# A change to a kernel

A Trainium2 kernel in raw Bass. Each change is traced through the code before it is run; then its result is given, and at the end why.

## The inputs

From the reference program:

~~~python
D_MODEL = 1024
BATCH = 1
SEQ = 128
DEPTH = 2
DEC_BATCH = 1
DEC_SEQ = 512
PAST_LEN = 128
GRID_W = 64
HEAD_DIM = 64
H_A = 4
H_B = 8
H_C = 8
KV_C = 2
NA_KH = 8
NA_KW = 16
ROPE_THETA = 10000.0
N_EXPERTS = 16
N_GROUPS = 4
EXPERTS_PER_GROUP = N_EXPERTS // N_GROUPS
TOP_K = 2
D_EXPERT = 256
Q_BLOCK = 128
N_BRANCH = 3
BRANCH_W = H_B * HEAD_DIM
LN_EPS = 1e-5
RMS_EPS = 1e-6
IN_SPLITS = (2 * H_A * HEAD_DIM, 2 * H_A * HEAD_DIM, H_A * 2 * HEAD_DIM,
             H_B * HEAD_DIM, H_B * HEAD_DIM, H_B * HEAD_DIM,
             H_C * HEAD_DIM, KV_C * HEAD_DIM, KV_C * HEAD_DIM)
V_PIECES = (2, 5, 8)
kernel_name = 'hybrid_diffusion_parallel_mixer_step'
~~~

The reference program's inputs, by name, type and shape:

~~~text
x_prompt: float32 [1, 128, 1024]
x_sample: float32 [1, 512, 1024]
c: float32 [1, 1024]
cache_a_k: float32 [1, 2, 128, 2, 4, 64]
cache_a_v: float32 [1, 2, 128, 4, 128]
cache_b_k: float32 [1, 2, 128, 8, 64]
cache_b_v: float32 [1, 2, 128, 8, 64]
cache_c_k: float32 [1, 2, 128, 2, 64]
cache_c_v: float32 [1, 2, 128, 2, 64]
c_ctx: float32 [1024]
w_mod: float32 [2, 1024, 6144]
b_mod: float32 [2, 6144]
w_in: float32 [2, 1024, 3840]
w_gate: float32 [2, 1024, 3072]
b_gate: float32 [2, 3072]
lam: float32 [2, 4, 64]
a_subln: float32 [2, 128]
rpb: float32 [2, 8, 15, 31]
c_qnorm: float32 [2, 64]
c_knorm: float32 [2, 64]
w_br: float32 [2, 3, 512, 1024]
w_o: float32 [2, 1024, 1024]
ln_g: float32 [2, 2, 1024]
ln_b: float32 [2, 2, 1024]
w_router: float32 [1024, 16]
router_bias: float32 [16]
moe_w1: float32 [2, 16, 1024, 256]
moe_w3: float32 [2, 16, 1024, 256]
moe_w2: float32 [2, 16, 256, 1024]
~~~

## The kernel

This version passes the check below. Parts that the changes do not touch are left out, as marked.

~~~python
import math
import numpy as np
import concourse.bass as bass
from concourse import mybir
from contextlib import ExitStack
D = 1024
KB = D // 128
DEPTH = 2
LAT = 4
NT = LAT + 1
CTX = LAT
TOK = NT * 128
LTOK = LAT * 128
HD = 64
NE = 16
DE = 256
GRID_W, ROWS, NA_KW = 64, 8, 16
GW = GRID_W // LAT
LN_EPS, RMS_EPS = 1e-5, 1e-6
ALPHA = (2.0 * DEPTH) ** 0.25
SLOTS = 6
ITEMS = 17
SLOT_COUNT = ITEMS + 1
TAIL_FILL = (0, 0, 8)
FILL = (
    ((4, 6, 0),) + 16 * ((0, 4, 3),) + ((0, 6, 0),),
    ((4, 6, 0),) + 16 * ((0, 4, 3),) + ((0, 6, 0),),
    ((0, 4, 0),) + 8 * ((0, 3, 4), (0, 3, 3)) + ((0, 4, 0),),
)
PIECE = 2048
FAR = -1e30
MOD_FIRST, MOD_LATER = (0, 1, 2, 3), (4, 5, 6, 7, 8, 9, 10, 11)
CHUNKS = {0: (0, 1, 2), 1: (3, 4, 5), 2: (6, 7)}
CHUNK_TYPE = ("q", "k", "v", "q", "k", "v", "q", "kv")
def piece_order():
    order = []
    for br in range(3):
        for c in CHUNKS[br]:
            order += [("mod", MOD_LATER[c], 0), ("mod", MOD_LATER[c], 1)]
            order += [("in", c, 0)] + [("in", c, 1)] * (c < 7)
        order += [("gate", br, q) for q in range(4)]
        order += [("br", br, mg) for mg in range(2)]
    order += [("o", n, h) for n in range(2) for h in range(2)]
    for e in range(NE):
        order += [("w1", e), ("w3", e), ("w2", e)]
    return order
BLOCKS = TOK // 128
EXTRA = (2 * TOK - 1) // 128
MOD_PIECES = [("mod", cg, hf) for cg in MOD_FIRST for hf in range(2)]
PIECES = piece_order()
WALL = MOD_PIECES + PIECES
NM, NP = len(MOD_PIECES), len(PIECES)
AHEAD = 2
POOL_GATES, POOL_OFFSETS = 2, NT - 2
OPEN_AT = NT + 2 - len(MOD_FIRST)
PIECES += [("w1", NE), ("w3", NE), ("w2", NE)]
NB = NE + 1
MOE0 = WALL.index(("w1", 0))
def loads_by(i):
    return i // SLOTS + (i % SLOTS >= AHEAD)
def key_tiles(br, r):
    return list(range(max(r - 1, 0), min(r + 2, LAT))) if br == 1 else list(range(LAT))
def values_at(br, r):
    tiles = key_tiles(br, r)
    return [5] + tiles if br == 1 and r % 2 == 1 else tiles + [5]
def lat(i):
    return divmod(i - 1, 4)
def chunks(br, i):
    if i == 0:
        return 1 if br == 0 else 2
    return (1, 2, 3)[br]
def unit_done(i):
    return i // 4 if i % 4 == 0 else None
def build_kernel(nc, A, OUT):
    f32, bf16, u32, i32 = mybir.dt.float32, mybir.dt.bfloat16, mybir.dt.uint32, mybir.dt.int32
    ALU, ACT, AX = mybir.AluOpType, mybir.ActivationFunctionType, mybir.AxisListType
    ctx = ExitStack()
    def sb(name, shape):
        return ctx.enter_context(nc.sbuf_tensor(name, shape, f32))
    sems = []
    def sem(name):
        s = ctx.enter_context(nc.semaphore(name))
        sems.append(s)
        return s
    with ctx:
        ring = sb("ring", [128, SLOTS, PIECE])
        hT = sb("hT", [128, KB, TOK])
        zT = sb("zT", [128, KB, TOK])
        ident = sb("ident", [128, 128])
        sel = sb("sel", [128, 2])
        cosT = sb("cosT", [128, LAT, HD])
        sinT = sb("sinT", [128, LAT, HD])
        mask = sb("mask", [128, LAT, 3 * GW])
        cs = sb("cs", [128, KB, 32])
        half = sb("half", [128, 16])
        wr = sb("wr", [128, KB, NE])
        rbias = sb("rbias", [128, NE])
        eidx = sb("eidx", [128, NE])
        par = sb("par", [128, 48 + 24 + 128 + 64 + 64 + 256 + 2])
        bmod, bgate = par[:, 0:48], par[:, 48:72]
        subln, qnw, knw = par[:, 72:200], par[:, 200:264], par[:, 264:328]
        lam, laminit = par[:, 328:584], par[:, 584:586]
        nlam = sb("nlam", [128, 1])
        modcol = sb("modcol", [128, 48, 2])
        gsm = sb("gsm", [128, 2, 512])
        lt = ctx.enter_context(nc.sbuf_tensor("lt", [128, 128], bf16))
        ones = ctx.enter_context(nc.sbuf_tensor("ones", [128, 128], bf16))
        tokid = ctx.enter_context(nc.sbuf_tensor("tokid", [128, NT, 2], bf16))
        selbf = ctx.enter_context(nc.sbuf_tensor("selbf", [128, NT, NE], bf16))
        iota1 = sb("iota1", [128, 128])
        ebase = sb("ebase", [128, 2, NE])
        idx = ctx.enter_context(nc.sbuf_tensor("idx", [128, NE + 1], u32))
        yrow = ctx.enter_context(nc.sbuf_tensor("yrow", [128, 2, NT], u32))
        ovi = ctx.enter_context(nc.sbuf_tensor("ovi", [128, EXTRA + 1], i32))
        small_i = sb("small_i", [128, 2])
        nmax = sb("nmax", [128, 16])
        rsum = sb("rsum", [128, 16])
        rinv = sb("rinv", [128, 32])
        cmax, csum, cinv = sb("cmax", [128, 8]), sb("csum", [128, 8]), sb("cinv", [128, 8])
        cratio = sb("cratio", [128, 4])
        ratio = sb("ratio", [128, 2])
        small = sb("small", [128, 64])
        R = sb("R", [128, 26112])
        def area(start, size):
            return R[:, start:start + size]
        QT = area(0, 2560).rearrange("p (b t) -> p b t", b=4)
        KT = area(2560, 3072).rearrange("p (s t) -> p s t", s=4)
        V = area(5632, 3072).rearrange("p (t e) -> p t e", t=6)
        P = area(8704, 2560).rearrange("p (s a k) -> p s a k", s=2, a=2)
        oT = area(11264, 2560).rearrange("p (b t) -> p b t", b=4)
        PT = area(13824, 1280).rearrange("p (a k) -> p a k", a=2)
        modraw = area(14336, 512)
        MB = area(15104, 3072).rearrange("p (s k) -> p s k", s=2)
        WB = area(18176, 768).rearrange("p (s r u) -> p s r u", s=2, r=ROWS)
        SG = area(18944, 5120).rearrange("p (m t) -> p m t", m=KB)
        tok = area(24064, 1024).rearrange("p (s k) -> p s k", s=2)
        tmpA, tmpB = area(25088, 512), area(25600, 512)
        x = area(0, 5120).rearrange("p (t n) -> p t n", t=NT)
        rows = area(5120, 6144).rearrange("p (a n) -> p a n", a=6)
        rowsB = area(18944, 2048).rearrange("p (a n) -> p a n", a=2)
        SH = area(15872, 2048).rearrange("p (v n) -> p v n", v=2)
        SC = area(24064, 2048).rearrange("p (v n) -> p v n", v=2)
        G1 = area(13824, 2048).rearrange("p (v n) -> p v n", v=2)
# ... lines 144 to 149 left out
        ovq = area(12960, 6 * 64).rearrange("p (a c) -> p a c", a=6)
        ovt = area(13824, 2 * EXTRA * 64).rearrange("p (a j c) -> p a j c", a=2, j=EXTRA)
        G2 = area(15872, 2048).rearrange("p (v n) -> p v n", v=2)
        zf = zT[:].rearrange("p k t -> p (k t)")
        xg = zf[:, 0:3072].rearrange("p (s n) -> p s n", s=3)
        xgT = zf[:, 3072:5120].rearrange("p (s k t) -> p s k t", s=2, k=KB)
        ysb = area(18944, 2048).rearrange("p (s n) -> p s n", s=2)
        he = area(23040, 512).rearrange("p (s m t) -> p s m t", s=2, m=2)
        sig = area(23552, 256).rearrange("p (m t) -> p m t", m=2)
        hot = area(23808, 640).bitcast(bf16).rearrange("p (s t n) -> p s t n", s=2, t=NT)
        Y1 = zf.rearrange("p (t n) -> p t n", t=NT)
        Y2 = area(20480, 5120).rearrange("p (t n) -> p t n", t=NT)
        ps = ctx.enter_context(nc.psum_tensor("ps", [128, 8, 512], f32))
        def flat(bank, n):
            return ps[:, bank:bank + 2, :].rearrange("p b n -> p (b n)")[:, 0:n]
        sg = [zT[:], SG, SG]
        score_all = ps[:, 0:4, :].rearrange("p b n -> p (b n)")
        pair_score = score_all[:, 0:1792].rearrange("p (a n) -> p a n", a=2)[:, :, 0:640]
        bank_score = score_all.rearrange("p (a n) -> p a n", a=2)[:, :, 0:512]
        y_init = ctx.enter_context(nc.semaphore("output_rows_filled"))
        full = [sem(f"piece_loaded_{s}") for s in range(SLOTS)]
        freed = sem("pieces_used")
        consts_in, cs_in, sel_in = sem("constants_loaded"), sem("conditions_loaded"), sem("selector_loaded")
        par_in = sem("layer_parameters_loaded")
        cache_k_in, cache_v_in = sem("cache_k_loaded"), sem("cache_v_loaded")
        bias_in = sem("bias_loaded")
        x_in, rows_in = sem("x_loaded"), sem("rows_loaded")
        x_out, new_k_out, new_v_out = sem("x_stored"), sem("new_k_stored"), sem("new_v_stored")
        pe_mod, pe_ext = sem("mod_rows_summed"), sem("mod_columns_summed")
        pe_xT, pe_acc, pe_tp = sem("x_transposed"), sem("projected"), sem("qk_transposed")
        pe_first = sem("first_keys_scored")
        pe_score, pe_pt, pe_pv = sem("scores_ready"), sem("probs_transposed"), sem("values_mixed")
        pe_at = sem("diff_out_transposed")
        pe_gate, pe_br, pe_y = sem("gate_ready"), sem("branch_ready"), sem("y_ready")
        pe_rt, pe_h, pe_e = sem("router_ready"), sem("hidden_ready"), sem("expert_ready")
        v_chain = sem("dve_chain")
        a_mod, a_hT, a_copy, a_qk = sem("mod_rows_kept"), sem("hT_ready"), sem("unit_copied"), sem("qk_kept")
        a_exp, a_pt, a_oT, a_sg = sem("exp_ready"), sem("probsT_kept"), sem("diff_oT_kept"), sem("sigmoid_ready")
        a_rt, a_esg = sem("router_sigmoid"), sem("expert_sigmoid")
        a_gs, mrow_out = sem("mod_rows_summed_kept"), sem("mod_rows_stored")
        g_in, g2_in = sem("modulation_rows_loaded"), sem("second_gate_loaded")
        h_out, y_out = [sem("expert_inputs_stored_0"), sem("expert_inputs_stored_1")], [sem("expert_outputs_stored_0"), sem("expert_outputs_stored_1")]
        xg_in = [sem(f"tokens_gathered_{s}") for s in range(3)]
        yt_in = [sem(f"outputs_gathered_{t}") for t in range(NT)]
        a_xg, a_y, a_ln = sem("expert_input_kept"), sem("expert_output_kept"), sem("x_scaled")
        a_w, pe_rank, pe_idx, pe_xg = sem("first_output_weighed"), sem("ranks_counted"), sem("slots_filled"), sem("tokens_transposed")
        v_h2, v_rt, v_hot, v_idx, v_nmr = sem("h2_ready"), sem("chosen_ready"), sem("slot_onehot_ready"), sem("slot_tokens_ready"), sem("mean_ready")
        v_yrow, v_ov = sem("output_rows_ready"), sem("extra_blocks_ready")
        v_mod, v_unit, v_bias, v_max = sem("mod_columns_ready"), sem("unit_normed"), sem("scores_moved"), sem("max_ready")
        v_rinv, v_prow, v_oev, v_anorm = sem("rinv_ready"), sem("probs_normed"), sem("o_kept"), sem("diff_out_normed")
        v_sq, v_z, v_G, v_ln = sem("squares_summed"), sem("z_ready"), sem("gate_rows_kept"), sem("x_normed")
        v_lnv, v_he = sem("variance_ready"), sem("expert_hidden_kept")
        v_sum, g_gated = sem("outputs_summed"), sem("outputs_gated")
        v_gain, g_x = sem("gain_applied"), sem("offset_added")
        v_lam, v_x = sem("lambda_dots"), sem("x_final")
        a_lam = sem("lambda_exps")
        g_rs, g_mb, g_zero = sem("rstd_ready"), sem("bias_masked"), sem("kT_zeroed")
        all_sems = range(sems[0].num, sems[-1].num + 1)
        class Chain:
            def __init__(self, eng):
                self.eng, self.n = eng, {}
            def step(self, ins, s, wait=True):
                ins.then_inc(s, 1)
                self.n[s.num] = self.n.get(s.num, 0) + 1
                if wait:
                    self.eng.wait_ge(s, self.n[s.num])
            def count(self, s):
                return self.n.get(s.num, 0)
        PU = [(br, c, t) for br in range(3) for c in CHUNKS[br] for t in range(NT)]
        QU = [i for i, (br, c, t) in enumerate(PU) if CHUNK_TYPE[c] != "v"]
        def by_dve(c, t):
            return c in (6, 7) or (c in (0, 1) and t < LAT)
        DU = [i for i, (br, c, t) in enumerate(PU) if by_dve(c, t)]
        AU = [i for i, (br, c, t) in enumerate(PU) if not by_dve(c, t) or c == 7]
        NEW_K = [i for i, (br, c, t) in enumerate(PU) if t == CTX and CHUNK_TYPE[c] in ("k", "kv")]
        def item(br, i):
            return ITEMS * br + i
        def max_done(br, i):
            return item(br, i) + 1
        def exps_done(br, i):
            return item(br, i) + 1
        def moved(br, i):
            return {0: 1, 1: 2 + i, 2: ITEMS + 2}[br]
        PTC = []
        for br in range(3):
            for s in range(1, SLOT_COUNT + 2):
                if s <= ITEMS:
                    PTC += [(br, "probs", s - 1, c) for c in range(chunks(br, s - 1))]
                if br == 0 and s >= 3 and unit_done(s - 3) is not None:
                    PTC.append((br, "out", unit_done(s - 3), 0))
        ptc_at = {k: n for n, k in enumerate(PTC)}
        def chunk_banks(c):
            br, kind, i, n = c
            if kind == "probs" and br == 0 and i:
                return (3, 4)
            return (3 + (n == 1),)
        def same_bank_before(n):
            own = chunk_banks(PTC[n])
            return max((j for j in range(n) if set(own) & set(chunk_banks(PTC[j]))), default=None)
        def probs_kept(br, i):
            return probs_ready(br, i, chunks(br, i) - 1)
        def probs_ready(br, i, c):
            return len([k for k in PTC[:ptc_at[(br, "probs", i, c)] + 1] if k[1] == "probs"])
        def unit_no(br, u):
            return 5 * br + u
        def width(br, r):
            return 128 * (len(key_tiles(br, r)) + 1)
        def fills(br):
            n = [TAIL_FILL[br] * 2]
            for before, between, after in FILL[br]:
                n += [before, between, after]
            assert sum(n) == 16 * KB, (br, sum(n))
            return n
        def halves(br, s, at):
            n = fills(br)
            j = 0 if s is None else 1 + 3 * s + at
            done = sum(n[:j])
            return range(done // KB, (done + n[j]) // KB)
        MB_AT = [0, 384, 768, 1280]
        MB_ZERO = (256, 1152)
        MB_ROW = [0, 256, 768, 1152]
        def further_ranks(ch, j):
            emask, rk = route[:, 12, 0, :], route[:, 13, :, 0]
            col = slice(j, j + 1) if isinstance(j, int) else j
            ch.step(nc.vector.tensor_scalar(emask, ebase[:, 1, :], 3.0, None, ALU.mult), v_chain)
            ch.step(nc.vector.tensor_scalar(emask, emask, ovf[:, 0, col], None, ALU.is_equal), v_chain)
            ch.step(nc.vector.tensor_tensor(route[:, 14], route[:, 9], emask.unsqueeze(1).to_broadcast([128, NT, NE]), ALU.mult), v_chain)
            ch.step(nc.vector.reduce_sum(rk.unsqueeze(2), route[:, 14], axis=AX.X), v_chain)
            ch.step(nc.vector.tensor_scalar(rk, rk, ovf[:, 1, col], None, ALU.subtract), v_chain)
        def norm_stats(ch, t):
            st = lnst[:, 16 * (t % 2):16 * (t % 2) + 16]
            o = 4 * (t % 2)
            for n in range(2):
                ch.step(nc.vector.bn_stats(st[:, 6 * n:6 * n + 6], x[:, t, 512 * n:512 * n + 512]), v_chain)
            ch.step(nc.vector.bn_aggr(st[:, 12:14], st[:, 0:12]), v_chain)
            ch.step(nc.vector.tensor_scalar(small[:, 34 + o:35 + o], st[:, 13:14], LN_EPS, None, ALU.add), v_lnv)
        def norm_shift(dve, ch, t, n_pow):
            st = lnst[:, 16 * (t % 2):16 * (t % 2) + 16]
            o = 4 * (t % 2)
            dve.wait_ge(g_rs, n_pow + t + 1)
            ch.step(nc.vector.tensor_scalar(st[:, 14:15], st[:, 12:13], small[:, 32 + o:33 + o], -1.0, ALU.mult, ALU.mult), v_nmr)
        def norm_gain(ch, t, k):
            ch.step(nc.vector.tensor_tensor(x[:, t, :], x[:, t, :], rows[:, 2 + k, :], ALU.mult), v_chain)
            ch.step(nc.vector.tensor_tensor(x[:, t, :], x[:, t, :], rows[:, 4 + k, :], ALU.add), v_x)
        def scale_tile(act, ch, t, n):
            act.wait_ge(v_nmr, n)
            ch.step(nc.scalar.activation(x[:, t, :], x[:, t, :], ACT.Identity, scale=small[:, 32 + 4 * (t % 2):33 + 4 * (t % 2)],
                                         bias=lnst[:, 16 * (t % 2) + 14:16 * (t % 2) + 15]), a_ln)
        def scale_power(pool, ch, n, t):
            pool.wait_ge(v_lnv, n)
            o = 4 * (t % 2)
            ch.step(nc.gpsimd.tensor_tensor(small[:, 32 + o:33 + o], small[:, 34 + o:35 + o], half[:, 0:1], ALU.pow), g_rs)
        def open_sp(sp, lay):
            for i in range(NM):
                if i >= SLOTS:
                    sp.wait_ge(freed, i - SLOTS + 1)
                sp.dma_start(ring[:, i % SLOTS, :], A["wall"][lay, i]).then_inc(full[i % SLOTS], 16)
            last_in = {j: max(i for i in range(NM) if i % SLOTS == j) for j in range(AHEAD)}
            for j in sorted(last_in, key=last_in.get):
                sp.wait_ge(freed, last_in[j] + 1)
                sp.dma_start(ring[:, j, :], A["wall"][lay, NM + j]).then_inc(full[j], 16)
            for s in range(SLOTS):
                sp.wait_ge(full[s], 16 * (len(range(s, NM, SLOTS)) + (s < AHEAD)))
        def open_pe(pe):
            for i, cg in enumerate(MOD_FIRST):
                if i:
                    pe.wait_ge(a_mod, i)
                for hf in range(2):
                    n = 2 * i + hf
                    pe.wait_ge(full[n % SLOTS], 16 * (n // SLOTS + 1))
                    w = ring[:, n % SLOTS, :].rearrange("p (k n) -> p k n", k=4)
                    for j in range(4):
                        last = nc.tensor.matmul(ps[32 * j:32 * j + 32, 6, :], cs[:, 4 * hf + j, :], w[:, j, :], start=hf == 0, stop=hf == 1)
                last.then_inc(pe_mod, 1)
                pe.wait_ge(a_mod, i + 1)
                if i:
                    pe.wait_ge(v_mod, i)
                for b in range(4):
                    last = nc.tensor.matmul(ps[:, 7, 2 * b:2 * b + 2], modraw[:, 128 * b:128 * b + 128], sel[:, 0:2], start=True, stop=True)
                    if b in (1, 2):
                        last.then_inc(freed, 1)
                last.then_inc(pe_ext, 1)
        def open_act(act, ch, i):
            act.wait_ge(pe_mod, i + 1)
            ch.step(nc.scalar.copy(modraw[:], ps[:, 6, :]), a_mod)
        def open_dve(dve, ch, i):
            cg = MOD_FIRST[i]
            if i == 0:
                dve.wait_ge(par_in, 16)
            dve.wait_ge(pe_ext, i + 1)
            dst = modcol[:, 4 * cg:4 * cg + 4, :]
            b = bmod[:, 4 * cg:4 * cg + 4].unsqueeze(2).to_broadcast([128, 4, 2])
            scale = cg in (2, 3)
            ch.step(nc.vector.tensor_tensor(dst, ps[:, 7, 0:8].rearrange("p (b v) -> p b v", v=2), b, ALU.add), v_chain if scale else v_mod)
            if scale:
                ch.step(nc.vector.tensor_scalar(dst, dst, 1.0, None, ALU.add), v_mod)
        with nc.Block() as block:
            names = [("ident", ident), ("cosT", cosT), ("sinT", sinT),
                     ("mask", mask), ("wr", wr), ("rbias", rbias), ("eidx", eidx), ("iota1", iota1), ("ebase", ebase)]
            @block.sync
            def _(sp):
                sp.dma_start(cs[:], A["cs"]).then_inc(cs_in, 16)
                sp.dma_start(sel[:], A["sel"]).then_inc(sel_in, 16)
                sp.dma_start(par[:], A["par"][0]).then_inc(par_in, 16)
                open_sp(sp, 0)
            @block.gpsimd
            def _(pool):
                nc.gpsimd.memset(half[:], -0.5).then_inc(g_rs, 1)
            @block.tensor
            def _(pe):
                pe.wait_ge(sel_in, 16)
                pe.wait_ge(v_z, 1)
                open_pe(pe)
            @block.scalar
            def _(act):
                ch = Chain(act)
                act.wait_ge(cs_in, 16)
                nc.scalar.activation(hT[:, :, 0:32], cs[:], ACT.Sigmoid).then_inc(a_sg, 1)
                act.dma_start(zf[:, 0:256 + 2 * NT], A["counting"]).then_inc(rows_in, 16)
                act.dma_start(x[:], A["x"].rearrange("t p n -> p t n")).then_inc(x_in, 16)
                for n, t in names:
                    act.dma_start(t[:], A[n]).then_inc(consts_in, 16)
                for i in range(len(MOD_FIRST)):
                    open_act(act, ch, i)
                act.wait_ge(x_in, 16)
                act.wait_ge(consts_in, 16 * len(names))
                for s in range(SLOTS):
                    act.wait_ge(full[s], 16 * (len(range(s, NM, SLOTS)) + (s < AHEAD)))
                for lo in range(NE + 1, NE + EXTRA, 4):
                    n = min(4, NE + EXTRA - lo)
                    act.dma_start(A["y_rows"][lo:lo + n], A["x"][0:n]).then_inc(y_init, 16)
            @block.vector
            def _(dve):
# ... lines 383 to 393 left out
        with nc.Fori(0, DEPTH) as layer:
            with nc.Block() as block:
# ... lines 396 to 420 left out
                    def powers(dst, src):
                        ch.step(nc.gpsimd.tensor_tensor(dst, src, half[:, 0:dst.shape[1]], ALU.pow), g_rs)
                    def load_bias(b):
                        pool.dma_start(WB[:], A["bias"][layer, 2 * b:2 * b + 2].rearrange("s p r u -> p s r u")).then_inc(bias_in, 16)
# ... lines 425 to 486 left out
                    def spread(dst, q, s):
                        for v in range(2):
                            pool.dma_start(dst[:, v, :], A["mrows"][v, q].partition_broadcast(128)).then_inc(s, 16)
# ... lines 490 to 496 left out
                    def gather(e, s):
                        pool.indirect_dma_start(out=xg[:, s, :], out_offset=None, in_=A["h_rows"],
                                                in_offset=bass.IndirectOffsetOnAxis(ap=idx[:, e:e + 1], axis=0)).then_inc(xg_in[s], 16)
# ... lines 500 to 519 left out
                def _(pe):
                    piece, owed, waited = [0], [0], set()
                    def take(kind, j=0):
                        i = piece[0] + j
                        assert PIECES[i][0] == kind, (PIECES[i], kind)
                        if i not in waited and i >= AHEAD:
                            waited.add(i)
                            pe.wait_ge(full[i % SLOTS], 16 * loads_by(i))
                        return ring[:, i % SLOTS, :]
                    def used(n):
                        owed[0] += n
                        piece[0] += n
                    def mm(out, w, m, start, stop, frees=True, **kw):
                        ins = nc.tensor.matmul(out, w, m, start=start, stop=stop, **kw)
                        if frees and owed[0]:
                            owed[0] -= 1
                            ins.then_inc(freed, 1)
                        return ins
# ... lines 538 to 551 left out
                    def mod_rows(cg):
                        pe.wait_ge(a_mod, n_cg[0])
                        if n_cg[0] > 1:
                            pe.wait_ge(a_gs, n_cg[0] - 1)
                        mm(ps[0:2, 7, :], sel[:, 0:2], modraw[:], True, True, frees=False).then_inc(pe_ext, 1)
                    def transpose_x(first):
                        for k in range(KB):
                            if k >= 2:
                                pe.wait_ge(a_hT, 2 * (first + k - 1))
                            for t in range(NT):
                                last = nc.tensor.transpose(ps[:, 2 * (k % 2) + (t == CTX), 128 * (t % LAT):128 * (t % LAT) + 128],
                                                           x[:, t, 128 * k:128 * k + 128], ident[:])
                            last.then_inc(pe_xT, 1)
# ... lines 565 to 578 left out
                    def project(br):
# ... lines 580 to 603 left out
                        if br == 2:
                            for q in (len(QU) - 2, len(QU) - 1):
                                fill(br, TAIL_FILL[br])
                                transpose_unit(q)
                    filled, n_first = [0], [0]
# ... lines 609 to 626 left out
                    def key_slot(br, b):
                        return b if br < 2 else b // 2
                    def score_tile(br, b, a, r, out, k0, n):
                        lo = 64 * a
                        return nc.tensor.matmul(out, QT[lo:lo + 64, b, 128 * r:128 * r + 128], KT[lo:lo + 64, key_slot(br, b), k0:k0 + n],
                                                start=True, stop=True)
                    def scores(br, i):
# ... lines 634 to 649 left out
                        if br == 1:
                            tiles = key_tiles(br, r)
                            n = 128 * len(tiles)
                            at, c = (128, 0) if r % 2 else (0, n)
                            for a in range(2):
                                score_tile(br, b, a, r, ps[:, 2 * a, at:at + n], 128 * tiles[0], n)
                            for a in range(2):
                                last = score_tile(br, b, a, r, ps[:, 2 * a, c:c + 128], 640, 128)
# ... lines 658 to 666 left out
                    def chunk_free(br, kind, i, c):
                        j = same_bank_before(ptc_at[(br, kind, i, c)])
                        if j is not None and PTC[j][0] == br:
                            if PTC[j][1] == "out":
                                pe.wait_ge(a_oT, PTC[j][2] + 1)
                            else:
                                pe.wait_ge(a_pt, probs_ready(br, PTC[j][2], PTC[j][3]))
# ... lines 674 to 716 left out
                    def transpose_out(u):
                        pe.wait_ge(v_anorm, u + 1)
                        chunk_free(0, "out", u, 0)
                        for r in range(4):
                            last = nc.tensor.transpose(ps[:, 3, 128 * r:128 * r + 128], tok[:, u % 2, 128 * r:128 * r + 128], ident[:])
                        last.then_inc(pe_at, 1)
                    def attend(br):
                        for s in range(SLOT_COUNT):
# ... lines 725 to 737 left out
                            else:
                                fill(br, after)
                            if br == 0 and s >= 3 and unit_done(s - 3) is not None:
                                transpose_out(unit_done(s - 3))
                    def branch_out(br, m, ks):
                        b = 6 * (m % 2)
                        w = take("br").rearrange("p (k n) -> p k n", k=4)
                        for k in ks:
                            wk = w[:, k, 128 * (m % 4):128 * (m % 4) + 128]
                            mm(ps[:, b, :], wk, oT[:, k, 0:512], k == 0, k == 3)
                            last = mm(ps[:, b + 1, 0:128], wk, oT[:, k, 512:640], k == 0, k == 3, frees=False)
                        return last
# ... lines 750 to 771 left out
                    def transpose_h2(t):
                        pe.wait_ge(v_h2, t + 1)
                        if t:
                            pe.wait_ge(a_hT, 2 * KB + t)
                        for k in range(KB):
                            last = nc.tensor.transpose(ps[:, 6 + k // 4, 128 * (k % 4):128 * (k % 4) + 128],
                                                       h2[:, t % 2, 128 * k:128 * k + 128], ident[:])
                        last.then_inc(pe_xT, 1)
                    pe.wait_ge(v_z, 3 * KB)
                    def router(t):
                        pe.wait_ge(a_hT, 2 * KB + t + 1)
                        for k in range(KB):
                            last = mm(ps[:, 5, NE * t:NE * t + NE], hT[:, k, 128 * t:128 * t + 128], wr[:, k, :], k == 0, k == KB - 1,
                                      frees=k < KB - 1)
                        last.then_inc(pe_rt, 1)
# ... lines 787 to 807 left out
                    def fill_slots(e):
                        pe.wait_ge(v_hot, e + 1)
                        if e:
                            pe.wait_ge(v_idx, e)
                        for t in range(NT):
                            last = nc.tensor.matmul(ps[:, 6, 0:2], hot[:, e % 2, t, :], tokid[:, t, :], start=t == 0, stop=t == NT - 1)
                        last.then_inc(pe_idx, 1)
                    def transpose_tokens(e):
                        pe.wait_ge(xg_in[e % 3], 16 * (e // 3 + 1))
                        if e:
                            pe.wait_ge(a_xg, e)
                        for k in range(KB):
                            last = nc.tensor.transpose(ps[:, 2 + k // 4, 128 * (k % 4):128 * (k % 4) + 128],
                                                       xg[:, e % 3, 128 * k:128 * k + 128], ident[:])
                        last.then_inc(pe_xg, 1)
                    def hidden(e, j, w):
                        w = w.rearrange("p (k n) -> p k n", k=8)
                        for m in range(2):
                            for k in range(KB):
                                last = mm(ps[:, e % 2, 128 * (2 * j + m):128 * (2 * j + m) + 128], w[:, k, 128 * m:128 * m + 128],
                                          xgT[:, e % 2, k, :], k == 0, k == KB - 1, frees=k < KB - 1)
                        return last
                    def expert_out(e, w):
                        pe.wait_ge(v_he, e + 1)
                        if e:
                            pe.wait_ge(a_y, e)
                        w = w.rearrange("p (m n) -> p m n", m=2)
                        for n in range(2):
                            for m in range(2):
                                last = mm(ps[:, 4 + n, :], he[:, e % 2, m, :], w[:, m, 512 * n:512 * n + 512], m == 0, m == 1, frees=False)
                        last.then_inc(pe_e, 1)
                    for e in range(3):
                        fill_slots(e)
                    transpose_tokens(0)
                    for e in range(NB):
                        pe.wait_ge(a_xg, e + 1)
                        if e >= 2:
                            pe.wait_ge(v_he, e - 1)
                        hidden(e, 0, take("w1", int(e > 0)))
                        if e + 1 < NB:
                            transpose_tokens(e + 1)
                        if e:
                            expert_out(e - 1, take("w2"))
                            used(2)
                            hidden(e, 1, take("w3")).then_inc(pe_h, 1)
                            used(1)
                        else:
                            hidden(e, 1, take("w3", 1)).then_inc(pe_h, 1)
                            used(2)
                        if e + 3 < NB:
                            fill_slots(e + 3)
                    expert_out(NB - 1, take("w2"))
                    used(1)
                    assert piece[0] == len(PIECES)
                @block.scalar
                def _(act):
                    ch = Chain(act)
                    act.wait_ge(v_lam, 2)
                    ch.step(nc.scalar.activation(small[:, 2:4], small[:, 0:2], ACT.Exp), a_lam)
                    n_cg = [0]
                    def keep_mod(cg):
                        act.wait_ge(pe_mod, n_cg[0] + 1)
                        ch.step(nc.scalar.copy(modraw[:], ps[:, 6, :]), a_mod)
                        n_cg[0] += 1
                    def store_mod(cg):
                        k = MOD_LATER.index(cg)
                        act.wait_ge(pe_ext, k + 1)
                        if k >= 2:
                            act.wait_ge(mrow_out, 16 * (k - 1))
                        ch.step(nc.scalar.copy(gsm[0:2, k % 2, :], ps[0:2, 7, :]), a_gs)
                        if k:
                            act.wait_ge(mrow_out, 16 * k)
                        act.dma_start(A["mrows"][:, k // 2, 512 * (k % 2):512 * (k % 2) + 512], gsm[0:2, k % 2, :]).then_inc(mrow_out, 16)
                    def modulate(first, sc, sh):
                        for k in range(KB):
                            act.wait_ge(pe_xT, first + k + 1)
                            b = 2 * (k % 2)
                            for v, (dst, src) in enumerate(((hT[:, k, 0:512], ps[:, b, :]), (hT[:, k, 512:640], ps[:, b + 1, 0:128]))):
                                ch.step(nc.scalar.activation(dst, src, ACT.Identity, scale=modcol[:, sc + k, v:v + 1],
                                                             bias=modcol[:, sh + k, v:v + 1]), a_hT)
                    modulate(0, 8, 0)
                    act.wait_ge(x_out, 16)
                    act.wait_ge(pe_xT, KB)
                    def tok_free(q):
                        if q >= 2:
                            act.wait_ge(pe_tp, q - 1)
                            n = len([i for i in NEW_K if i in QU and QU.index(i) <= q - 2])
                            if n:
                                act.wait_ge(new_k_out, 16 * n)
                    def keep_unit(q):
                        br, c, t = PU[QU[q]]
                        act.wait_ge(pe_tp, q + 1)
                        nb = 2 if c == 7 else 4
                        src = ps[:, 4 + q % 2, 0:128 * nb].rearrange("p (b t) -> p b t", b=nb)
                        if CHUNK_TYPE[c] == "q":
                            ch.step(nc.scalar.activation(QT[:, :, 128 * t:128 * t + 128], src, ACT.Copy, scale=HD ** -0.5), a_qk)
                        else:
                            ch.step(nc.scalar.copy(KT[:, 0:nb, 128 * t:128 * t + 128], src), a_qk)
                    def project(br):
                        for c in CHUNKS[br]:
                            keep_mod(MOD_LATER[c])
                            for t in range(NT):
                                i = PU.index((br, c, t))
                                if i in AU:
                                    act.wait_ge(pe_acc, i + 1)
                                    if CHUNK_TYPE[c] in ("v", "kv"):
                                        if t == CTX and br:
                                            act.wait_ge(new_v_out, 16 * br)
                                        dst, src = (V[:, t, :], ps[:, i % 4, :]) if c < 7 else (V[:, t, 0:128], ps[:, i % 4, 128:256])
                                    else:
                                        q = QU.index(i)
                                        tok_free(q)
                                        dst, src = tok[:, q % 2, :], ps[:, i % 4, :]
                                    ch.step(nc.scalar.copy(dst, src), a_copy)
                                if t == 0:
                                    store_mod(MOD_LATER[c])
                                if i and i - 1 in QU and PU[i - 1][0] == br and i + 1 < len(PU):
                                    keep_unit(QU.index(i - 1))
                        if br == 2:
                            gates(br, range(1))
                            keep_unit(len(QU) - 2)
                            gates(br, range(1, 2))
                            keep_unit(len(QU) - 1)
                    def gates(br, hs):
                        for h in hs:
                            m, part = divmod(h, 2)
                            if br == 0 and h == 0:
                                act.wait_ge(v_lam, 3)
                            if br == 2 and h == 0:
                                act.wait_ge(v_z, 2 * KB)
                            act.wait_ge(pe_gate, 16 * br + h + 1)
                            ch.step(nc.scalar.activation(sg[br][:, m, 320 * part:320 * part + 320], ps[:, 6 + part, 0:320], ACT.Tanh,
                                                         scale=0.5, bias=bgate[:, 8 * br + m:8 * br + m + 1]), a_sg)
                    def exps(br, i):
                        act.wait_ge(v_max, max_done(br, i))
                        if i == 0:
                            ch.step(nc.scalar.activation(P[:, 0, :, 0:512], P[:, 0, :, 0:512], ACT.Exp), a_exp)
                            return
                        if i >= 2:
                            act.wait_ge(pe_pt, probs_ready(br, i - 2, chunks(br, i - 2) - 1))
                        n = 2 * (i % 8)
                        w = width(br, lat(i)[1])
                        for a in range(2):
                            dst = P[:, i % 2, a, 0:w]
                            src = dst if br == 1 else pair_score[:, a, :]
                            ins = nc.scalar.activation(dst, src, ACT.Exp, bias=nmax[:, n + a:n + a + 1], accum_out=rsum[:, n + a:n + a + 1])
                        ch.step(ins, a_exp)
                    def keep_probs(br, i):
                        for c in range(chunks(br, i)):
                            act.wait_ge(pe_pt, probs_ready(br, i, c))
                            if c == 0 and i:
                                act.wait_ge(pe_pv, item(br, i))
                            if i and br == 0:
                                dst, src = PT[:, 0, :], flat(3, 640)
                            elif i and br == 2 and c == 2:
                                dst, src = PT[:, :, 512:640], ps[:, 3, 0:256].rearrange("p (a k) -> p a k", a=2)
                            else:
                                w = 512 if i == 0 or br == 2 else width(br, lat(i)[1])
                                dst, src = PT[:, c, 0:w], ps[:, 3 + c, 0:w]
                            ch.step(nc.scalar.copy(dst, src), a_pt)
                    def keep_out(u):
                        act.wait_ge(pe_at, u + 1)
                        src = ps[:, 3, :]
                        dst = oT[:, :, 512:640] if u == 0 else oT[:, u - 1, 0:512]
                        ch.step(nc.scalar.copy(dst, src.rearrange("p (b t) -> p b t", b=4) if u == 0 else src), a_oT)
                    def attend(br):
                        for s in range(SLOT_COUNT):
                            if s:
                                gates(br, halves(br, s, 0))
                            if s < ITEMS:
                                exps(br, s)
                            if s:
                                keep_probs(br, s - 1)
                            gates(br, [h for at in range(3) for h in halves(br, s, at) if s == 0 or at])
                            if br == 0 and s >= 3 and unit_done(s - 3) is not None:
                                keep_out(unit_done(s - 3))
                        if br == 0:
                            keep_out(4)
                    for br in range(3):
                        project(br)
                        attend(br)
                    def keep_h2(t):
                        act.wait_ge(v_h2, t + 1)
                        act.dma_start(A["h_rows"][128 * t:128 * t + 128, :], h2[:, t % 2, :]).then_inc(h_out[t % 2], 16)
                        act.wait_ge(pe_xT, KB + t + 1)
                        ch.step(nc.scalar.copy(hT[:, :, 128 * t:128 * t + 128], flat(6, 1024).rearrange("p (k t) -> p k t", k=KB)), a_hT)
                    for t in range(NT):
                        if t:
                            keep_h2(t - 1)
                        scale_tile(act, ch, t, t + 1)
                    keep_h2(NT - 1)
                    act.wait_ge(pe_rt, NT)
                    ch.step(nc.scalar.activation(route[:, 0].rearrange("p t e -> p (t e)"), ps[:, 5, 0:NT * NE], ACT.Sigmoid), a_rt)
                    def keep_tokens(e):
                        act.wait_ge(pe_xg, e + 1)
                        if e >= 2:
                            act.wait_ge(pe_h, e - 1)
                        ch.step(nc.scalar.copy(xgT[:, e % 2].rearrange("p k t -> p (k t)"), flat(2, 1024)), a_xg)
                    def keep_output(e):
                        act.wait_ge(pe_e, e + 1)
                        if e >= 2:
                            act.wait_ge(y_out[e % 2], 16 * (e // 2))
                        ch.step(nc.scalar.copy(ysb[:, e % 2, :], flat(4, 1024)), a_y)
                        act.dma_start(A["y_rows"][e], ysb[:, e % 2, :]).then_inc(y_out[e % 2], 16)
                    keep_tokens(0)
                    for e in range(NB):
                        if e + 1 < NB:
                            keep_tokens(e + 1)
                        if e:
                            keep_output(e - 1)
                        act.wait_ge(pe_h, e + 1)
                        if e:
                            act.wait_ge(v_he, e)
                        ch.step(nc.scalar.activation(sig.rearrange("p m t -> p (m t)"), ps[:, e % 2, 0:256], ACT.Sigmoid), a_esg)
                    keep_output(NB - 1)
                    for s in range(2):
                        act.wait_ge(y_out[s], 16 * len(range(s, NB, 2)))
                @block.vector
                def _(dve):
                    ch = Chain(dve)
                    V_ = nc.vector
                    lv = lam.rearrange("p (a b n) -> p a b n", a=2, b=2)
                    lp = tmpA[:, 0:128].rearrange("p (a n) -> p a n", a=2)
                    ch.step(V_.tensor_tensor(lp, lv[:, :, 0], lv[:, :, 1], ALU.mult), v_lam)
                    ch.step(V_.reduce_sum(small[:, 0:2], lp, axis=AX.X), v_lam)
                    dve.wait_ge(a_lam, 1)
                    ch.step(V_.tensor_tensor(nlam[:], small[:, 3:4], small[:, 2:3], ALU.subtract), v_chain)
                    ch.step(V_.tensor_tensor(nlam[:], nlam[:], laminit[:, 0:1], ALU.subtract), v_chain)
                    ch.step(V_.tensor_scalar(subln, subln, laminit[:, 1:2], None, ALU.mult), v_chain)
                    ch.step(V_.tensor_scalar(bgate, bgate, 0.5, None, ALU.mult), v_lam)
                    def rope(dst, src, t, nh, s):
                        c = cosT[:, t, :].unsqueeze(1).to_broadcast([128, nh, HD])
                        sn = sinT[:, t, :].rearrange("p (i b) -> p i b", b=2)
                        sp2 = src.rearrange("p h (i b) -> p h i b", b=2)
                        tb = tmpB[:, 0:HD * nh].rearrange("p (h i b) -> p h i b", h=nh, b=2)
                        ch.step(V_.tensor_tensor(dst, src, c, ALU.mult), v_chain)
                        for a in range(2):
                            sa = sn[:, :, a].unsqueeze(1).to_broadcast([128, nh, HD // 2])
                            ch.step(V_.tensor_tensor(tb[:, :, :, a], sp2[:, :, :, 1 - a], sa, ALU.mult), v_chain)
                        ch.step(V_.tensor_tensor(dst, dst, tb.rearrange("p h i b -> p h (i b)"), ALU.add), s)
                    def mean_squares(n, w):
                        ch.step(V_.tensor_tensor(tmpB[:, 0:n * w], tmpA[:, 0:n * w], tmpA[:, 0:n * w], ALU.mult), v_chain)
                        ch.step(V_.reduce_sum(small[:, 0:n], tmpB[:, 0:n * w].rearrange("p (h d) -> p h d", h=n), axis=AX.X), v_chain)
                        ch.step(V_.tensor_scalar(small[:, 0:n], small[:, 0:n], 1.0 / w, RMS_EPS, ALU.mult, ALU.add), v_sq)
                    def rms_scaled(n, w):
                        dve.wait_ge(g_rs, ch.count(v_sq))
                        a = tmpA[:, 0:n * w].rearrange("p (h d) -> p h d", h=n)
                        ch.step(V_.tensor_tensor(a, a, small[:, 8:8 + n].unsqueeze(2).to_broadcast([128, n, w]), ALU.mult), v_chain)
                        return a
# ... lines 1057 to 1087 left out
                    def project(br):
                        for c in CHUNKS[br]:
                            for t in range(NT):
                                i = PU.index((br, c, t))
                                if i in DU:
                                    unit(i)
# ... lines 1094 to 1169 left out
                    def norm_output(u):
                        a = rms_scaled(4, 128)
                        if u == 0:
                            dve.wait_ge(new_k_out, 16)
                        if u >= 2:
                            dve.wait_ge(pe_at, u - 1)
                        ch.step(V_.tensor_tensor(tok[:, u % 2, :].rearrange("p (h d) -> p h d", h=4), a,
                                                 subln.unsqueeze(1).to_broadcast([128, 4, 128]), ALU.mult), v_anorm)
                    def attend(br):
                        for s in range(ITEMS + 2):
                            done = unit_done(s - 2) if s >= 2 else None
                            if s < ITEMS:
                                maxima(br, s)
                            if done is not None:
                                output(br, done)
                            if s < ITEMS:
                                finish(br, s)
                            if done is not None and br == 0:
                                norm_output(done)
                    for br in range(3):
                        project(br)
# ... lines 1191 to 1229 left out
                    def plane(k):
                        return route[:, k]
                    def tiny(k):
                        return route[:, 18 + k // 4, :, 4 * (k % 4):4 * (k % 4) + 4]
                    def op2(dst, a, b, op):
                        ch.step(V_.tensor_tensor(dst, a, b, op), v_chain)
                    def wide(a, n):
                        return a.to_broadcast([128, NT, n])
# ... lines 1238 to 1241 left out
                    T = [tiny(k) for k in range(8)]
# ... lines 1243 to 1251 left out
                    def first_best(dst, v, idx, n, tmp, top):
                        ch.step(V_.reduce_max(top, v, axis=AX.X), v_chain)
                        op2(tmp, v, wide(top, n), ALU.is_equal)
                        op2(tmp, tmp, idx.unsqueeze(1).to_broadcast([128, NT, n]), ALU.mult)
                        ch.step(V_.reduce_max(top, tmp, axis=AX.X), v_chain)
                        op2(dst, tmp, wide(top, n), ALU.is_equal)
# ... lines 1258 to 1277 left out
                    def slot_onehot(e):
                        if e >= 2:
                            dve.wait_ge(pe_idx, e - 1)
                        if e == NE:
                            further_ranks(ch, 0)
                            ch.step(V_.tensor_tensor(hot[:, e % 2], route[:, 13, :, 0:1].to_broadcast([128, NT, 128]),
                                                     iota1[:].unsqueeze(1).to_broadcast([128, NT, 128]), ALU.is_equal), v_hot)
                            return
                        ch.step(V_.tensor_tensor(hot[:, e % 2], rk1[:, :, e:e + 1].to_broadcast([128, NT, 128]),
                                                 iota1[:].unsqueeze(1).to_broadcast([128, NT, 128]), ALU.is_equal), v_hot)
                    def slot_tokens(e):
                        dve.wait_ge(pe_idx, e + 1)
                        ch.step(V_.reduce_sum(small_i[:, 0:1], ps[:, 6, 0:2], axis=AX.X), v_chain)
                        ch.step(V_.tensor_copy(idx[:, e:e + 1], small_i[:, 0:1]), v_idx)
# ... lines 1292 to 1366 left out
                        def _(sp):
                            first = sp.value_load(ovi[0:1, bass.ds(j, 1)], min_val=0, max_val=3 * (NE - 1))
                            for s in range(3):
                                sp.dma_start(ring[:, s, :], A["wall"][layer, first + (MOE0 + s)]).then_inc(full[s], 16)
                            for s in range(3):
                                sp.wait_ge(full[s], 16)
                        @block.gpsimd
                        def _(pool):
                            pool.wait_ge(v_idx, 1)
                            pool.indirect_dma_start(out=xg[:, 0, :], out_offset=None, in_=A["h_rows"],
                                                    in_offset=bass.IndirectOffsetOnAxis(ap=idx[:, NE:NE + 1], axis=0)).then_inc(xg_in[0], 16)
                            pool.wait_ge(xg_in[0], 16)
                            pool.dma_reset(all_sems)
# ... lines 1380 to 1434 left out
                def _(sp):
                    sp.dma_start(par[:], A["par"][following]).then_inc(par_in, 16)
                    sp.wait_ge(yt_in[NT // 2], 32)
                    open_sp(sp, following)
                @block.tensor
                def _(pe):
                    open_pe(pe)
# ... lines 1442 to 1461 left out
                def _(act):
                    ch = Chain(act)
                    for s in range(NT + 2):
                        if s < NT:
                            act.wait_ge(yt_in[s], 32)
                            ch.step(nc.scalar.activation(Y1[:, s, :], Y1[:, s, :], ACT.Copy, scale=wts[:, 0, s:s + 1]), a_w)
                        if s >= 2:
                            scale_tile(act, ch, s - 2, s - 1)
                        if s >= OPEN_AT:
                            open_act(act, ch, s - OPEN_AT)
# ... lines 1472 to 1499 left out
            def _(sp):
                sp.dma_start(OUT["y"].rearrange("t p n -> p t n"), x[:]).then_inc(x_out, 16)
                sp.wait_ge(x_out, 16)
def positions():
    g, r, c = np.meshgrid(np.arange(LAT), np.arange(ROWS), np.arange(GW), indexing="ij")
    return (r * GRID_W + g * GW + c).ravel()
def rope_tables():
    t = positions()
    n = HD // 4
    freqs = (np.float32(10000.0) ** (-np.arange(n, dtype=np.float32) / np.float32(n))).astype(np.float32)
    ang = np.concatenate([(t // GRID_W).astype(np.float32)[:, None] * freqs,
                          (t % GRID_W).astype(np.float32)[:, None] * freqs], -1)
    cos, sin = np.cos(ang), np.sin(ang)
    c = np.stack([cos, cos], -1).reshape(LAT, 128, HD)
    s = np.stack([-sin, sin], -1).reshape(LAT, 128, HD)
    return (np.ascontiguousarray(a.transpose(1, 0, 2).astype(np.float32)) for a in (c, s))
def window_mask():
    m = np.full((128, LAT, 3 * GW), FAR, np.float32)
    for g in range(LAT):
        for ci in range(GW):
            c = g * GW + ci
            cs = min(max(c - NA_KW // 2, 0), GRID_W - NA_KW)
            for u in range(3 * GW):
                k = GW * (g - 1) + u
                if cs <= k < cs + NA_KW:
                    m[ci::GW, g, u] = 0
    return m
def lay_out(i):
    f = np.float32
    L = DEPTH
# ... lines 1530 to 1555 left out
    def kparts(w, n0, n1):
        w = w[:, n0:n1]
        return w.reshape(-1, 128, n1 - n0).transpose(1, 0, 2).reshape(128, -1)
# ... lines 1559 to 1629 left out
def kernel(**inputs):
# ... lines 1631 to 1635 left out
    A = {k[3:]: nc.dram_tensor(k, v.shape, f32, kind="ExternalInput").ap() for k, v in arrays.items()}
    A["x_state"] = nc.dram_tensor("x_state", (NT, 128, D), f32, kind="Internal").ap()
    A["h_rows"] = nc.dram_tensor("h_rows", (TOK, D), f32, kind="Internal").ap()
    A["y_rows"] = nc.dram_tensor("y_rows", (NE + EXTRA, 128, D), f32, kind="Internal").ap()
    A["mrows"] = nc.dram_tensor("mrows", (2, 4, D), f32, kind="Internal").ap()
    shapes = {"y": (NT, 128, D), "ak": (DEPTH, 128, 512), "av": (DEPTH, 128, 512), "bk": (DEPTH, 128, 512),
              "bv": (DEPTH, 128, 512), "ck": (DEPTH, 128, 128), "cv": (DEPTH, 128, 128)}
    OUT = {k: nc.dram_tensor("out_" + k, s, f32, kind="ExternalOutput").ap() for k, s in shapes.items()}
# ... lines 1644 to 1653 left out
~~~

## The check

Each version is built for the chip and then run in the instruction-level simulator with its race detector on. The run must end, and the outputs must be finite and agree with the reference within bounds. A version can fail by a data race, a semaphore race, a deadlock, NaN or inf, wrong values, a read of memory that it has not written, or a refusal by the build. The simulator fills memory that was never written with NaN and refuses most reads of bytes that still belong to an earlier tile.

## Change 1, to the kernel above

~~~diff
--- before.py
+++ after.py
@@ -21,11 +21,11 @@
 SLOTS = 6
 ITEMS = 17
 SLOT_COUNT = ITEMS + 1
-TAIL_FILL = (0, 0, 8)
+TAIL_FILL = (0, 0, 0)
 FILL = (
-    ((4, 6, 0),) + 16 * ((0, 4, 3),) + ((0, 6, 0),),
-    ((4, 6, 0),) + 16 * ((0, 4, 3),) + ((0, 6, 0),),
-    ((0, 4, 0),) + 8 * ((0, 3, 4), (0, 3, 3)) + ((0, 4, 0),),
+    17 * ((0, 0, 0),) + ((128, 0, 0),),
+    17 * ((0, 0, 0),) + ((128, 0, 0),),
+    17 * ((0, 0, 0),) + ((128, 0, 0),),
 )
 PIECE = 2048
 FAR = -1e30
~~~

### Trace

1. Contents of the diff.
 - `TAIL_FILL` changes from (0, 0, 8) to (0, 0, 0). It feeds the two `fill(br, TAIL_FILL[br])` calls on TensorE in `project(2)` and the first entry of `fills(br)`.
 - `FILL[0]` and `FILL[1]` change to 17 triples of zeros, then (128, 0, 0). This is the gate work in `attend` for slots 0..17. It touches ring pieces ("gate"), banks 6 and 7, `pe_gate`, `a_sg` and `freed`.
 - `FILL[2]` changes the same way.
 - No shape, buffer or semaphore is added.

2. Does the build-time count still hold? `fills(br)` sums TAIL_FILL*2 plus all triples and asserts 16 * KB = 128. New: 0 + 128 = 128 for each branch. Old branch 2: 16 + 4 + 8*(7+6) + 4 = 128. Both hold, and each tuple has 18 triples, matching SLOT_COUNT = 18. The assert closes this.

3. Which gate halves does ScalarE expect in `attend`? `halves(br, s, at)` uses j = 1 + 3*s + at, done = sum(n[:j]), and returns range(done//8, (done+n[j])//8).
 - s=0: done 0, n 0, giving range(0, 0).
 - s=8: the same.
 - s=17, at=0: done 0, n 128, giving range(0, 16).
 - s=17, at=1: done 128, giving range(16, 16).
 
 So ScalarE runs all 16 halves at s=17, before `keep_probs(br, 16)`. For branches 0 and 1 the totals agree with TensorE's 128 steps.

4. Can branch 0 stall on the ring? Gate pieces follow the last "in" piece. `used` leaves `owed` frees to be paid by later `mm` calls, and no gate `mm` comes before slot 17. Is a gate piece then withheld by a debt? Its slot was last held by the piece six earlier; the debt printed in `mm` covers only the newest pieces, and is paid as the gate matmuls start. The bodies of `project` and `fill` are partly left out, so the exact debt is not visible; nothing printed shows a stall. At h=0 ScalarE waits `v_lam` 3, which the `bgate` scaling supplies after the two lambda steps.

5. Banks 6 and 7 in branches 0 and 1: `gates` reads `ps[:, 6 + part, 0:320]` after `pe_gate` reaches 16*br + h + 1. The TensorE wait for reuse is in `fill`, left out. `keep_probs` reads banks 3 and 4, so that neighbour on ScalarE does not meet the gate banks. No fault follows from the printed lines.

6. Branch 2 on ScalarE. Do its `project` calls follow the constants? They do not:
 `gates(br, range(1))`, `keep_unit(len(QU) - 2)`, `gates(br, range(1, 2))`, `keep_unit(len(QU) - 1)`.
 These run halves 0 and 1 whatever TAIL_FILL says. Half 0 waits `act.wait_ge(pe_gate, 16 * br + h + 1)` = 33, half 1 waits 34. In the old version TensorE did `fill(2, 8)` twice in `project(2)`, exactly one half of KB = 8 matmul steps each, giving 33 and 34.

7. Who produces 33 now? Branches 0 and 1 yield 16 + 16 = 32. TensorE in `project(2)` calls `fill(2, 0)` for q = 28 and q = 29 (QU has 10 units a branch, 30 in all), then `transpose_unit(q)`. Zero steps cannot complete a half, and the schedule places all 128 steps at slot 17 of `attend(2)`. ScalarE therefore waits for 33 until TensorE reaches slot 17.

8. Can TensorE reach slot 17 with ScalarE stopped there? ScalarE still owes `keep_unit(28)` and `keep_unit(29)`, which write the last KT pieces (`a_qk`), and every `exps(2, i)` and `keep_probs(2, i)`. `scores`, `transpose_probs` and the slot body are partly left out, but `chunk_free` is printed: within branch 2 a chunk that reuses a bank does `pe.wait_ge(a_pt, probs_ready(...))`. For branch 2, item 0 has 2 chunks on banks 3 and 4; item 1 chunk 0 reuses bank 3, so it needs `a_pt` from `keep_probs(2, 0)`. That step stands after the gate wait in ScalarE's program. VectorE cannot stand in: `a_pt` is stepped only by ScalarE, and ScalarE is a strict FIFO. The circle closes: ScalarE waits `pe_gate` 33, while TensorE needs ScalarE's branch-2 attention work before it makes 33.

9. Is another fault behind it? Halves 0 and 1 would also be done twice, once in `project(2)` and once through `halves(2, 17, 0)` = range(0, 16), leaving two surplus `a_sg` steps. That place is not reached.

10. Weighing. Branches 0 and 1 keep matching counts. In branch 2 the fixed pair of halves in ScalarE's `project` disagrees with a tail fill of zero, and this happens on every schedule. The forecast is a circular wait during layer 0, branch 2; a bank conflict in the unprinted `fill` remains only a possibility.

Verdict before the run: it deadlocks (chance of passing: 3 in 100).

### Result

The version deadlocked.

~~~text
DeadlockException: Deadlock detected!
simulate(): machine quiescent with 11 timeline(s) still parked — deadlock:
  Core 0: PE waits for ACT, ACT waits for PE.
  The program has branches, so an instruction said to be still to come may never run.
  Core 0: PE is stuck at I-2722 (EventSemaphore, just before kernel.py:631): qk_kept (Sem140) is 28 and must be >= 30. ACT I-4750 (Activation, kernel.py:903) adds 1 on each pass of its loop, and ACT is stuck in that loop at I-5462; 29 more instructions would add to it.
  Core 0: ACT is stuck at I-5462 (Activation, kernel.py:939): gate_ready (Sem130) is 32 and must be >= 33. PE I-1437 (Matmult, kernel.py:533) adds 1 on each pass of its loop, and PE is stuck in that loop at I-2722; 47 more instructions would add to it.
  Core 0: DVE is stuck at I-6964 (TensorReduce, kernel.py:1101): scores_ready (Sem126) is 34 and must be >= 35. PE I-1079 (Matmult, kernel.py:631) adds 1 on each pass of its loop, and PE is stuck in that loop at I-2722; 50 more instructions would add to it
~~~

## Trying a fix

Steps 6 to 8 found it: ACT's `gate_ready` 32 of 33 is half 0 in `project(2)`, and PE's `qk_kept` 28 of 30 is the two `keep_unit` calls behind it. Taking these halves from `halves(br, None, 0)` lets ScalarE follow `TAIL_FILL`.

~~~diff
--- before.py
+++ after.py
@@ -925,7 +925,7 @@
                                     keep_unit(QU.index(i - 1))
                         if br == 2:
-                            gates(br, range(1))
+                            gates(br, halves(br, None, 0)[:1])
                             keep_unit(len(QU) - 2)
-                            gates(br, range(1, 2))
+                            gates(br, halves(br, None, 0)[1:])
                             keep_unit(len(QU) - 1)
                     def gates(br, hs):
~~~

With a tail of 0 both slices are empty, so the two `keep_unit` calls bring `a_qk` to 30, and each gate half runs once, at slot 17. The old tail of 8 would still give halves 0 and 1. Branches 0 and 1 already ran this placement. The remaining risk is a left-out wait or fixed gate count in branch 2, or an ordering that the early `v_z` wait supplied; none is visible. Chance of passing: 84 in 100.

The patched version passed the check.

The pass confirms that ScalarE's two literal ranges were the fault, and that no further fault shows in branch 2 under the check; the patched version was not run on a chip. The patch cures it and gives up nothing of the change. `TAIL_FILL[2]` back at 8, with 112 in the last triple of `FILL[2]`, would also restore the counts, but keeps two gate halves out of slot 17. A nonzero tail was not run with the patch.

## Why change 1 failed

The rule is that an engine may wait only for a count that its producer can reach without that engine's later work. It comes from the code and the message. In the original, `TAIL_FILL[2]` = 8 protected these lines: each `fill` call in `project(2)` supplied exactly the one half that ScalarE's literal range expected. A chip would hang too: the debugging page of the Trainium skill lists unsatisfiable semaphore waits among the causes of a hang.

The trace in hindsight. The forecast was right, and steps 6 and 7 decided it. Step 8 closed the circle through a later wait, `chunk_free` on `a_pt`, because the body of `scores` is partly left out. The run stopped earlier, on the copies from the two `keep_unit` calls that the same step names as still owed.

Step 4's doubt about the ring in branch 0 rested on left-out lines; the count that `pe_gate` had reached shows that both earlier branches issued all their gates. Step 5's doubt about banks 6 and 7 in `fill` is settled, as far as the check goes, by the pass of the patched version. Step 9's surplus of two `a_sg` steps (2 + 16 against 16) is gone there, because both slices of `halves(br, None, 0)` are empty.

To carry over. When a change moves work by editing a schedule constant, check each engine that consumes that work for literal counts, such as `range(1)`, that copy the old constant, and compare its wait values with what the producer has then issued.
